# A change to a kernel

A Trainium2 kernel in raw Bass. Each change is traced through the code before it is run; then its result is given, and at the end why.

## The inputs

From the reference program:

~~~python
D_MODEL = 1024
BATCH = 1
SEQ = 256
DEPTH = 2
HEAD_DIM = 64
BRANCH_WIDTH = 512
N_BRANCH = 4
SSM_HEADS = 8
SSM_HEAD_DIM = 64
SSM_INNER = SSM_HEADS * SSM_HEAD_DIM
SSM_GROUPS = 2
SSM_STATE = 128
SSM_CONV = 4
SSM_CHUNK = 256
SSM_CONV_CH = SSM_INNER + 2 * SSM_GROUPS * SSM_STATE
FOX_HEADS = 8
MOBA_HEADS = 8
MOBA_BLOCK = 256
MOBA_TOPK = 3
MOBA_Q_BLOCK = 64
DSA_HEADS = 8
IDX_HEADS = 4
IDX_DIM = 64
DSA_TOPK = 256
Q_BLOCK = 128
ROPE_THETA = 10000.0
FFN_HIDDEN = -(-8 * D_MODEL // (3 * 256)) * 256
EPS = 1e-6
IN_SPLITS = (
    SSM_INNER, SSM_INNER, SSM_GROUPS * SSM_STATE, SSM_GROUPS * SSM_STATE, SSM_HEADS,
    FOX_HEADS * HEAD_DIM, FOX_HEADS * HEAD_DIM, FOX_HEADS * HEAD_DIM, FOX_HEADS,
    MOBA_HEADS * HEAD_DIM, MOBA_HEADS * HEAD_DIM, MOBA_HEADS * HEAD_DIM,
    DSA_HEADS * HEAD_DIM, DSA_HEADS * HEAD_DIM, DSA_HEADS * HEAD_DIM,
    IDX_HEADS * IDX_DIM, IDX_DIM, IDX_HEADS,
)
D_IN = sum(IN_SPLITS)
MEM_LEN = 256
NORM_EPS = 1e-6
def setup_inputs(seed=0):
    out = dict(first_inputs(seed))
    for name, value in second_inputs(seed + 1).items():
        if name != "x":
            out[name + "_2"] = value
    return out
def setup_inputs(seed=0):
    import zlib
    import numpy as np
    out = dict(_drawn_inputs(seed))
    spreads = {}
    factors = {'b_gate': 4.061,
     'mla_norm_q_2': 8.0,
     'mla_norm_kv_2': 5.012,
     'sg_ln_g_2': 3.588,
     'sg_ln_b_2': 8.0,
     'gla_b_gate_2': 5.486,
     'gla_norm_2': 2.746,
     'dn_norm_2': 3.48,
     'norm_xattn_2': 8.0,
     'norm_mem_2': 5.727}
    for name, (base, spread) in spreads.items():
        noise = np.random.default_rng([zlib.crc32(name.encode()), seed]).standard_normal(out[name].shape)
        drawn = base * np.exp(spread * noise) if base else spread * noise
        out[name] = jnp.asarray(drawn.astype(out[name].dtype))
    for name, factor in factors.items():
        out[name] = (out[name] * factor).astype(out[name].dtype)
    return out
~~~

## The kernel

This version passes the check below. Parts that the changes do not touch are left out, as marked.

~~~python
from contextlib import ExitStack
from dataclasses import dataclass
import numpy as np
import concourse.bass as bass
from concourse import mybir
F32 = mybir.dt.float32
F32R = mybir.dt.float32r
BF16 = mybir.dt.bfloat16
I32 = mybir.dt.int32
U32 = mybir.dt.uint32
ALU = mybir.AluOpType
ACT = mybir.ActivationFunctionType
AX_X = mybir.AxisListType.X
P = 128
SEQ = 256
NT = SEQ // P
D = 1024
KD = D // P
# ... lines 19 to 22 left out
C_ID, C_U, C_MT, C_MQ, N_CONST = 0, 128, 640, 768, 896
# ... lines 24 to 90 left out
class Counting:
    def __init__(self, engine, done):
        self.engine, self.done = engine, done
    def wait_ge(self, sem, n):
        self.engine.wait_ge(sem, n + self.done[sem.name])
    def wait_for(self, sem, n):
        self.engine.wait_ge(sem, n)
    def dma_start(self, *args):
        return self.engine.dma_start(*args)
def earlier(n_first, n_second):
    return {name: n_first * GAINED_1.get(name, 0) + n_second * GAINED_2.get(name, 0)
# ... lines 102 to 114 stand in the diff
}
GAINED_2 = {
    "ix_ps": 14,
    "gpost_in": 16, "par_in": 112, "sgw_in": 16, "w_small": 48,
    "small_in": 112, "rope_ps": 32, "mem_in": 16, "par_ps": 1, "tr_ps": 16, "cq_ps": 2, "cq_used": 1, "full": 42, "half_used": 10,
# ... lines 120 to 137 left out
IN1 = [(0, 512, []), (0, 512, []), (2568, 512, []), (2568, 512, [])]
# ... lines 139 to 162 left out
N_IN1 = len(IN1)
FEW = [(0, 6416, 68), (68, 1516, 28), (96, 3056, 32)]
H_FEW, H_XBC = 4, 5
ROWS_1 = (19, 24)
C_IW, C_DT, C_FF = 64, 88, 120
N_GATE1 = 16
N_PARTS1 = N_IN1 + N_GATE1 + 12 + HID1 // 128 + KH1 // 2
ROPE = [("iqk", 0, 2, 9, 16, 12), ("iqk", 2, 1, 4, 16, 12), ("mq", 0, 2, 14, 21, 17), ("mq", 2, 2, 15, 22, 18),
# ... lines 171 to 179 stand in the diff
SPLITS = 4
HIDDEN = 3
SCRATCH = 256
BASE = 29056 - 16384 + SCRATCH
def first_block(nc, ctx, sems, n_chain, ps, x, x_in, con, con_in, con_bf, bfc, start, a):
    place = [BASE]
    def at(name, shape, dt=F32, offset=None):
        size = int(np.prod(shape[1:])) * (2 if dt == BF16 else 4)
        if offset is None:
            offset = place[0]
            place[0] = (offset + size + 31) // 32 * 32
        return nc.alloc_sbuf_tensor_at("a_" + name, shape, dt, offset=offset)
# ... lines 192 to 195 left out
    ident = con[:, C_ID:C_ID + P]
# ... lines 197 to 205 left out
    nlo, nhi = nsp[:, :, 0:SEQ], nsp[:, :, SEQ:2 * SEQ]
    base = place[0]
    gates = at("gates", [P, 32, SEQ])
# ... lines 209 to 215 left out
    base = place[0]
    ys = at("ys", [P, 4, 4, SEQ])
    rl = at("rl", [P, 4, 384], offset=base + 8192)
    hhi, hlo = (at(n, [P, HIDDEN, 2 * SEQ], F32R, offset=base + i * 6144) for i, n in enumerate(("hhi", "hlo")))
    swap0 = at("swap0", [P, 2, SEQ], offset=base + 14336)
# ... lines 221 to 227 stand in the diff
    sc8 = at("sc8", [P, 8, 384], offset=base + 4096)
    ahi, alo = (at(n, [P, 4, SEQ], F32R, offset=base + i * 4096) for i, n in enumerate(("ahi", "alo")))
    gpost2 = at("gpost2", [P, D], offset=base + 8192)
    probs = at("probs", [P, 8, SEQ])
    xm = probs[:, :, :].rearrange("p (t a) b -> p t (a b)", t=NT)
    base = place[0]
# ... lines 234 to 237 left out
    base = place[0]
    z = at("z", [P, NT, W1])
    gpost1 = at("gpost1", [P, D], offset=base)
    ffg = at("ffg", [P, 2, 2 * SEQ], offset=base)
    rt = at("rt", [P, 2, SEQ])
    par, parT = at("par", [NPAR1, P]), at("parT", [P, NPAR1])
# ... lines 244 to 252 left out
    pen = at("pen", [P, 384], BF16)
    top8 = at("top8", [P, 8])
# ... lines 255 to 263 stand in the diff
    isct = [isc[:, 0:P], isc[:, P:3 * P]]
    pent = [pen[:, 0:P], pen[:, P:3 * P]]
    rlt = [rl[:, :, 0:P], rl[:, :, P:3 * P]]
    con1_in = sem("con1_in")
    swap_in = [sem("sgw_in"), sem("w_small")]
    par_in, small_in, gpost_in = sem("par_in"), sem("small_in"), sem("gpost_in")
    landed = [sem(f"landed{i}") for i in range(SLOTS)]
    hi_ok, lo_ok = sem("hi_ok"), sem("lo_ok")
    full, free_a, free_v = (sem(n) for n in ("full", "free_a", "free_v"))
    par_ps, par_ok = sem("par_ps"), sem("par_ok")
    ssq_ok, ms_ok, msq_ok, rstd_ok = sem("ssq_ok"), sem("ms_ok"), sem("msq_ok"), sem("rstd_ok")
    xn_ok, x_ok, tr_ps, nhi_ok, nlo_ok = (sem(n) for n in ("xn_ok", "x_ok", "tr_ps", "nhi_ok", "nlo_ok"))
    silu_ok, init_ok, pad_ok = (sem(n) for n in ("silu_ok", "init_ok", "pad_ok"))
    few_ps, spv, spe, rope_ok = (sem(n) for n in ("few_ps", "spv", "spe", "rope_ok"))
    lcat_ok, cum_ps, cum_ok = sem("lcat_ok"), sem("cum_ps"), sem("cum_ok")
    cb_ps, cb_ok, xs_ps, xs_ok = sem("cb_ps"), sem("cb_ok"), sem("xs_ps"), sem("xs_ok")
    dec_ps, dec_ok, sc_ok = sem("dec_ps"), sem("dec_ok"), sem("sc_ok")
    y_ps, yt_ok, yt_ps, yt_out = sem("y_ps"), sem("yt_ok"), sem("yt_ps"), sem("yt_out")
# ... lines 282 to 284 left out
    ix_ps, ix_rl, isc_ok, pen_ok = (sem(n) for n in ("ix_ps", "ix_rl", "isc_ok", "pen_ok"))
    qk_ps, mx_ok, ex_ok, pt_ps = sem("qk_ps"), sem("mx_ok"), sem("ex_ok"), sem("pt_ps")
    pt_a, pt_v, pn_ok, o_ps, ot_ok = (sem(n) for n in ("pt_a", "pt_v", "pn_ok", "o_ps", "ot_ok"))
    sig_ok, yh_ok, yl_ok = sem("sig_ok"), sem("yh_ok"), sem("yl_ok")
    pr_ps, pr_free, mg_ok, mh_ok, ml_ok = (sem(n) for n in ("pr_ps", "pr_free", "mg_ok", "mh_ok", "ml_ok"))
    out_used, mix_ps, half_used = sem("out_used"), sem("mix_ps"), sem("half_used")
# ... lines 291 to 296 stand in the diff
        return src[bass.ds(l, 1), r:r + k * P, :].rearrange("a (k p) c -> p (a k) c", p=P)
    def branch_rows(l, n, j):
        return a["w_branch"][bass.ds(l, 1), n].rearrange("a (k p) c -> p (a k) c", p=P)[:, :, 512 * j:512 * j + 512]
    H_GATE = N_IN1
    H_BR = H_GATE + N_GATE1
    H_OUT = H_BR + 8
    H_FIN = H_OUT + 4
    H_DN = H_FIN + 2 * (HID1 // 256)
    H_END = H_DN + KH1 // 2
    parts = [(4, 512, lambda l, c=c, r=r: rows(a["w_in"], l, 4 * P * r, 4)[:, :, c:c + 512])
# ... lines 307 to 313 stand in the diff
              for j in range(2) for r in range(2)]
    parts += [(8, 256, lambda l, c=c, j=j: cols(a["w_ffn_in"], l, HID1 * j + 256 * c, 256))
              for c in range(2, HID1 // 256) for j in range(2)]
    parts += [(2, D, lambda l, i=i: rows(a["w_ffn_out"], l, 2 * i * P, 2)) for i in range(KH1 // 2)]
# ... lines 318 to 324 left out
    def high(l, h):
        return held(whi, SPLITS, l, h)
    def low(l, h):
        return held(wlo, SLOTS, l, h)
    order = []
    order += [("lead", name, t) for _, name in LEAD for t in range(NT)]
    for i in range(4, N_IN1 + N_GATE1):
        order += [("in", i, n) for n in range(len(IN1[i][2]))] if i < N_IN1 else [("gate", i - N_IN1)]
# ... lines 333 to 348 stand in the diff
        return buf[:, i % HIDDEN, :].rearrange("p (k c) -> p k c", k=2)
    def ends(l):
        at_ = lambda sem, n: (sem, n + earlier(l, 0)[sem.name])
        return Ends(used=[at_(*used[h]) for h in range(H_END - SLOTS, H_END - 1)] + [at_(dn_ps, 2)],
                    x=[at_(x_ok, 3), at_(x_ok, 4)], hidden=at_(hs_ok, KH1 // 2))
    def source_of(h, l):
        return parts[h][2](l)
    def gain_row(sp_):
# ... lines 357 to 368 stand in the diff
            sp_.dma_start(par[row:row + n, :], src).then_inc(par_in, 16)
            row += n
    def sync(sp_, l, prior, following):
        sp_ = Counting(sp_, earlier(l, 0))
        for h, (k, c, source) in enumerate(parts):
            if h >= SLOTS:
                sp_.wait_ge(*used[h - SLOTS])
            elif prior is not None:
                sp_.wait_for(*prior.used[h])
# ... lines 378 to 392 left out
            for r, (name, at_, n, src, issued, _) in enumerate(ROPE):
                if issued == h:
                    t, to = dst[name][:, at_:at_ + n, :], (swap0, swap1)[r % 2][:, 0:n, :]
                    sp_.wait_ge(*freed[unit["in", src, 0]])
                    if r >= 2:
                        sp_.wait_ge(free_v, r - 1)
                    for q in range(4):
                        of = q ^ 1 if n == 2 else (q ^ 1) % 2
                        sp_.dma_start(to[32 * q:32 * q + 32], t[32 * of:32 * of + 32]).then_inc(swap_in[r % 2], 16)
                    if n == 1:
                        sp_.dma_start(iqf[64:128, 3:4, :], iqf[0:64, 2:3, :]).then_inc(swap_in[r % 2], 16)
            if h == H_FEW:
                for to, c, n in FEW:
                    sp_.dma_start(raw(l, h)[:, :, to:to + n], cols(a["w_in"], l, c, n)
                                  ).then_inc(landed[number(l, h) % SLOTS], 16)
            else:
                sp_.dma_start(raw(l, h), source(l)).then_inc(landed[number(l, h) % SLOTS], 16)
            if h == 3:
# ... lines 411 to 426 stand in the diff
        act.wait_for(init_ok, 1)
        act.wait_for(*ready)
        nc.scalar.activation(dump[:, t, :], x[:, t, :], ACT.Square, accum_out=ssq[:, 0, t:t + 1]).then_inc(in_ms, 1)
        act.wait_ge(in_ms, 2 * t + 1)
        nc.scalar.activation(msq[:, 0, t:t + 1], ssq[:, 0, t:t + 1], ACT.Identity, bias=eps[:, 0:1], scale=1.0 / D
# ... lines 432 to 437 left out
    def scaled(e, t, gain):
        for c in (slice(0, D // 2), slice(D // 2, D)):
            nc.vector.scalar_tensor_tensor(xm[:, t, c], x[:, t, c], rstd[:, e, t:t + 1], gain[:, c], ALU.mult, ALU.mult
                                           ).then_inc(xn_ok, 1)
# ... lines 442 to 479 left out
    def tensor(pe, l, prior, following):
        T = nc.tensor
        pe = Counting(pe, earlier(l, 0))
        def bank(key):
            u = unit[key]
            if u >= 2:
                pe.wait_ge(*freed[u - 2])
            return ps[:, u % 2, :]
# ... lines 488 to 490 left out
        def block_of(out, h, c, m=None):
            for k in range(KD):
                for n, (w, x_) in enumerate(triple(h)):
                    mm = T.matmul(out, w[:, k, c:c + P], x_[:, k, :], start=k == 0 and n == 0,
                                  stop=k == KD - 1 and n == 2)
                if m is not None:
                    between(h, m, k)
            return mm
# ... lines 499 to 573 left out
        def value_rows(i):
# ... lines 575 to 577 left out
            for t in range(NT):
# ... lines 579 to 588 left out
                if i > first:
                    mm.then_inc(full, 1)
                elif t == 1:
                    mm.then_inc(half_used, 1)
        def in_fill(i):
# ... lines 594 to 596 left out
            pe.wait_ge(lo_ok, i + 1)
            for n, (kind, c, size, _, _) in enumerate(IN1[i][2]):
                b = bank(("in", i, n))
                for m in range(size):
                    if m == 1:
# ... lines 602 to 613 stand in the diff
                mm = T.transpose(ps[:, 2, t * P:(t + 1) * P], iqf[:, 2, t * P:(t + 1) * P], ident)
            mm.then_inc(few_ps, 1)
        def cumulate():
            pe.wait_ge(lcat_ok, 1)
# ... lines 618 to 623 left out
            mm.then_inc(cum_ps, 1)
        def state_scores():
            pe.wait_ge(cum_ok, 1)
# ... lines 627 to 755 left out
        def mid(i):
            if i == 12:
                state_scores()
            if i == 17:
                scan_out()
            for n in range(6):
                if i == Q_STEP[n] + 3:
                    pv(n)
                if i == Q_STEP[n] + 2:
                    p_turn(n)
                if i == Q_STEP[n]:
                    qk(n)
        def after(i):
            if i == 5:
                few_turn()
            if i == 10:
                cumulate()
            if i == 16:
                index_scores()
            if i == 19:
                y_turn()
        if prior is None:
            pe.wait_for(init_ok, 1)
            pe.wait_ge(gpost_in, 16)
# ... lines 780 to 786 left out
            pe.wait_for(con_bf, 3)
# ... lines 788 to 814 stand in the diff
            if t == 0:
                pe.wait_ge(lo_ok, h + 1)
                pe.wait_ge(ml_ok, i + 1)
            hi, lo = high(l, h), low(l, h)
            for kk in range(2):
                k = 2 * i + kk
                if i == 3 and t == 1 and kk == 1:
                    turn_tile(pe.engine, l, 1, 0)
                for half in range(2):
                    for j, (x_, w) in enumerate(((nlo, hi), (nhi, lo), (nhi, hi))):
                        mm = T.matmul(ps[:, 2 * t + half, :], x_[:, k, t * P:(t + 1) * P],
                                      w[:, kk, half * 512:(half + 1) * 512],
                                      start=k == 0 and j == 0, stop=k == KD - 1 and j == 2)
            if i == 3:
                mm.then_inc(mix_ps, 1)
            elif t == 1:
# ... lines 831 to 836 stand in the diff
        def ffn_rows(j, t):
            h = H_FIN + j
            hi, lo = high(l, h), low(l, h)
            if t == 0:
                pe.wait_ge(lo_ok, h + 1)
            if j < 2:
                pe.wait_ge(nlo_ok, 4 + 2 * t + j + 1)
# ... lines 844 to 848 left out
            if t == 1:
                mm.then_inc(half_used, 1)
        def hidden_turn(t):
            pe.wait_ge(mg_ok, 13 + t)
# ... lines 853 to 921 left out
    def scalar(act, l, prior, following):
        S = nc.scalar
        act = Counting(act, earlier(l, 0))
        def hi(h):
            if h < H_END:
                split_hi(act.engine, l, h, prior)
            elif following is not None:
                following.split_hi(act.engine, following.layer, h - H_END, ends(l))
        def squares(e, t, src):
            S.activation(dump[:, t, :], src, ACT.Square, accum_out=ssq[:, e, t:t + 1]).then_inc(ssq_ok, 1)
            n_ssq[0] += 1
            act.wait_ge(ssq_ok, n_ssq[0])
            S.activation(msq[:, e, t:t + 1], ssq[:, e, t:t + 1], ACT.Identity, bias=eps[:, 0:1], scale=1.0 / D
                         ).then_inc(ms_ok, 1)
        n_ssq = [0]
        def evict_lead(n):
            act.wait_ge(full, n + 1)
            S.copy((z, fv)[n // 2][:, n % 2, :], ps[:, n, :]).then_inc(free_a, 1)
        def evict(i):
            for n, (kind, c, size, name, at_) in enumerate(IN1[i][2]):
                u = unit["in", i, n]
                act.wait_ge(full, filled["in", i, n])
                b = ps[:, u % 2, :]
                if kind == "F":
                    ins = S.activation(dst[name][:, at_:at_ + size, :], b[:, 0:size * SEQ].rearrange(
                        "p (a b) -> p a b", a=size), ACT.Copy, scale=QSCALE.get(name, 1.0))
# ... lines 948 to 961 stand in the diff
                act.wait_ge(dec_ps, h + 1)
                S.activation(sc8[:, h, 0:SEQ], ps[:, 4 + j, 0:SEQ], ACT.Exp, bias=ncum[:, 0, h:h + 1])
                S.activation(sc8[:, h, SEQ:384], ps[:, 4 + j, SEQ:384], ACT.Exp,
                             bias=ncum[:, 1, h:h + 1]).then_inc(dec_ok, 1)
        def relus():
            act.wait_ge(ix_ps, 1)
            for t in range(NT):
                w = P * (t + 1)
                for j in range(2):
                    src = ps[:, 4 + 2 * j:6 + 2 * j, t * P:t * P + w]
# ... lines 972 to 980 left out
        def exps(n, half):
# ... lines 982 to 989 left out
            for s in range(4 * half, 4 * half + 4):
                ins = S.activation(probs[:, s, 0:w], L[:, s, 0:w], ACT.Exp,
                                   bias=nmx[:, n % 2, s:s + 1], accum_out=rsum[:, n % 2, s:s + 1])
            ins.then_inc(ex_ok, 1)
        def p_out(n):
# ... lines 995 to 1000 left out
            S.copy(pT[:, 0:4, 0:w], L[:, 0:4, 0:w]).then_inc(pt_a, 1)
# ... lines 1002 to 1010 left out
        def branch_hi(n):
            if n >= 2:
# ... lines 1013 to 1020 stand in the diff
            square_in(act.engine, l, 0, x_in[0])
            act.wait_for(first_in, 16)
            S.copy(high(l, 0)[:, 0:2, :], raw(l, 0)[:, 0:2, :]).then_inc(first_hi, 1)
            act.wait_for(landed[0], 16)
            S.copy(high(l, 0)[:, 2:4, :], raw(l, 0)[:, 2:4, :]).then_inc(hi_ok, 1)
# ... lines 1026 to 1031 left out
        for i in range(1, H_BR):
# ... lines 1033 to 1037 left out
            if i == 5:
                act.wait_ge(par_ok, 1)
            if 5 <= i <= N_IN1:
                if i - 1 == 22:
# ... lines 1042 to 1054 stand in the diff
                evict(i - 1)
            if i == 10:
                act.wait_ge(pad_ok, 2)
                S.activation(xbc[:, :, :], xbc[:, :, :], ACT.Silu).then_inc(silu_ok, 1)
                act.wait_ge(*freed[unit["lead", "z", 1]])
                S.activation(z[:, :, :], z[:, :, :], ACT.Silu).then_inc(silu_ok, 1)
            if i == 8:
                act.wait_ge(spv, 1)
                S.activation(sp[:, 2, :], sp[:, 1, :], ACT.Exp, scale=-1.0).then_inc(spe, 1)
                act.wait_ge(small_in, 64)
                S.activation(asg[:, 0:8], small[:, 1, :], ACT.Exp).then_inc(spe, 1)
            if i == 9:
                act.wait_ge(spv, 2)
                S.activation(sp[:, 4, :], sp[:, 3, :], ACT.Ln).then_inc(spe, 1)
            if i == 13:
                act.wait_ge(cb_ps, 1)
                S.copy(cb[:, :, :], ps[:, 2:4, 0:384]).then_inc(cb_ok, 1)
# ... lines 1072 to 1079 left out
            for n in range(6):
# ... lines 1081 to 1083 left out
                    exps(n, 1)
                if i == Q_STEP[n] + 2:
# ... lines 1086 to 1113 stand in the diff
            squares(2, t, ps[:, 2 * t:2 * t + 2, :].rearrange("p a b -> p (a b)"))
        def x_squares(t):
# ... lines 1116 to 1126 left out
        x_squares(1)
        hi(H_FIN + 3)
# ... lines 1129 to 1146 stand in the diff
                c = (i - 1 - H_FIN) // 2
                act.wait_ge(gate_sum, c - 1)
                S.activation(ffg[:, c % 2, :], ffg[:, c % 2, :], ACT.Silu).then_inc(fg_free, 1)
# ... lines 1150 to 1152 left out
            if 0 <= q < KH1 // 2:
                act.wait_ge(fu_free, q + 1)
                if q >= HIDDEN:
                    act.wait_ge(*used[H_DN + q - HIDDEN])
                S.copy(hidden_of(hhi, q), hid[:, 2 * q:2 * q + 2, :]).then_inc(hh_ok, 1)
# ... lines 1158 to 1193 left out
    def vector(dve, l, prior, following):
        V = nc.vector
# ... lines 1196 to 1200 left out
        def lo(h):
            if h < H_END:
                split_lo(dve.engine, l, h)
            elif following is not None:
                following.split_lo(dve.engine, following.layer, h - H_END)
# ... lines 1206 to 1369 left out
        def branch_lo(n):
            dve.wait_ge(yh_ok, n + 1)
# ... lines 1372 to 1398 stand in the diff
            dve.wait_for(first_hi, 1)
            V.tensor_tensor(low(l, 0)[:, 0:2, :], raw(l, 0)[:, 0:2, :], high(l, 0)[:, 0:2, :].bitcast(F32),
# ... lines 1401 to 1403 left out
            V.tensor_tensor(low(l, 0)[:, 2:4, :], raw(l, 0)[:, 2:4, :], high(l, 0)[:, 2:4, :].bitcast(F32),
                            ALU.subtract).then_inc(lo_ok, 1)
# ... lines 1406 to 1410 left out
        V.memset(xbcp[:, :, 0:3], 0.0).then_inc(pad_ok, 1)
        for i in range(2, H_BR):
# ... lines 1413 to 1463 left out
            if 27 <= i <= 30:
# ... lines 1465 to 1470 stand in the diff
                branch_lo(1)
        for i in range(H_BR, H_OUT):
            j = 2 * (i - H_BR)
# ... lines 1474 to 1479 stand in the diff
                branch_lo(3)
            gated(j)
            if i == H_OUT - 1:
# ... lines 1483 to 1492 stand in the diff
            if t == 1:
# ... lines 1494 to 1497 left out
        for i in range(H_FIN + 2, H_END - 1):
# ... lines 1499 to 1505 stand in the diff
            for t in range(NT):
# ... lines 1507 to 1515 left out
            if H_FIN + 4 < i <= H_DN and (i - H_FIN) % 2 == 0:
# ... lines 1517 to 1521 left out
                dve.wait_ge(fg_free, c + 1)
# ... lines 1523 to 1597 left out
def second_block(nc, ctx, sems, n_chain, ps, x, con, bfc, a, y):
    place = [BASE]
    def at(name, shape, dt=F32, offset=None):
        size = int(np.prod(shape[1:])) * (2 if dt == BF16 else 4)
        if offset is None:
            offset = place[0]
            place[0] = (offset + size + 31) // 32 * 32
        return nc.alloc_sbuf_tensor_at("b_" + name, shape, dt, offset=offset)
# ... lines 1606 to 1611 left out
    ident = con[:, C_ID:C_ID + P]
# ... lines 1613 to 1622 left out
    nlo, nhi = nsp[:, :, 0:SEQ], nsp[:, :, SEQ:2 * SEQ]
# ... lines 1624 to 1631 left out
    par, parT = at("par", [NPAR2, P]), at("parT", [P, NPAR2])
# ... lines 1633 to 1638 left out
    base = top - 12288 - 16384 - 32768
    merged = at("merged", [P, NT, D], offset=base)
    qT = at("qT", [MLA_D, 5, SEQ], offset=base)
    cT = at("cT", [P, 3, SEQ], offset=base + 5120)
    gates = at("gates", [P, 2, NT, D], offset=base + 8192)
# ... lines 1644 to 1672 left out
    base = top - 12288 - 16384
    qA = at("qA", [P, 4, P], offset=base)
    xm = probs[:, :, :].rearrange("p (t a) b -> p t (a b)", t=NT)
    base = base + 8192
# ... lines 1677 to 1679 left out
    base = place[0]
# ... lines 1681 to 1694 left out
    par_in, sgw_in, small_in, w_in_, mem_in = (sem(n) for n in ("par_in", "sgw_in", "small_in", "w_small", "mem_in"))
    landed = [sem(f"landed{i}") for i in range(SLOTS)]
    hi_ok, lo_ok, dch = sem("hi_ok"), sem("lo_ok"), sem("dch")
    cq_used, cq_ps, cq_out, full, free_a, free_v = (
        sem(n) for n in ("cq_used", "cq_ps", "cq_out", "full", "free_a", "free_v"))
    par_ps, sgw_ps, par_ok, wsT_ok, pad_ok = (sem(n) for n in ("par_ps", "sgw_ps", "par_ok", "wsT_ok", "pad_ok"))
    ssq_ok, ms_ok, msq_ok, rstd_ok, xn_ok, x_ok = (
        sem(n) for n in ("ssq_ok", "ms_ok", "msq_ok", "rstd_ok", "xn_ok", "x_ok"))
    tr_ps, nhi_ok, nlo_ok = sem("tr_ps"), sem("nhi_ok"), sem("nlo_ok")
    cn_ok, ct_ps, ct_ok, up_q, mq_ok = (sem(n) for n in ("cn_ok", "ct_ps", "ct_ok", "up_q", "mq_ok"))
    few_ps, spv, spe, lcat_ok, beta_ok = (sem(n) for n in ("few_ps", "spv", "spe", "lcat_ok", "beta_ok"))
# ... lines 1706 to 1710 left out
    cum_ps, df_ok, le_ok, lev_ok = sem("cum_ps"), sem("df_ok"), sem("le_ok"), sem("lev_ok")
# ... lines 1712 to 1714 left out
    cum_ok, eg_ok, dec_ps, dec_ok, lt_ok = (sem(n) for n in ("cum_ok", "eg_ok", "dec_ps", "dec_ok", "lt_ok"))
# ... lines 1716 to 1720 left out
    turn_ps, yh_ok, yl_ok, sig_ok = sem("turn_ps"), sem("yh_ok"), sem("yl_ok"), sem("sig_ok")
    pr_free, mg_ok, mh_ok, ml_ok = sem("pr_free"), sem("mg_ok"), sem("mh_ok"), sem("ml_ok")
    out_used, res_ps, r2_ok, half_used = sem("out_used"), sem("res_ps"), sem("r2_ok"), sem("half_used")
    mg_turned = sem("yt_ps")
# ... lines 1725 to 1727 left out
    up_ps, up_free, hs_ok, hh_ok, hl_ok, dn_used = (
        sem(n) for n in ("up_ps", "up_free", "hs_ok", "hh_ok", "hl_ok", "dn_used"))
    sum_a = sem("ix_ps")
    in_ms, in_rs, gpost_in = sem("in_ms"), sem("in_rs"), sem("gpost_in")
    fin_in, y_ok, y_done = sem("fin_in"), sem("y_ok"), sem("y_done")
    out_sq, out_ms, out_rs = sem("out_sq"), sem("out_ms"), sem("out_rs")
    def cols(src, l, c, n):
        return src[bass.ds(l, 1), :, c:c + n].rearrange("a (k p) c -> p (a k) c", p=P)
    def rows(src, l, r, k, c=None):
        src = src[bass.ds(l, 1), r:r + k * P, :] if c is None else src[bass.ds(l, 1), r:r + k * P, 0:c]
        return src.rearrange("a (k p) c -> p (a k) c", p=P)
    parts = [(4, 384, lambda l, i=i: rows(a["w_in_2"], l, 4 * P * i, 4, 384)) for i in range(2)]
# ... lines 1740 to 1773 left out
    def high(l, h):
        return held(whi, SPLITS, l, h)
    def low(l, h):
        return held(wlo, SLOTS, l, h)
# ... lines 1778 to 1786 left out
        elif h not in GATE_AT:
# ... lines 1788 to 1790 left out
    unit = {key: n for n, key in enumerate(order)}
    freed, n_freed = [], {free_a.name: 0, free_v.name: 0, pr_free.name: 0}
# ... lines 1793 to 1796 left out
    filled = {key: n + 1 for n, key in enumerate(key for key in order if key[0] != "turn")}
    used = [(cq_used, 1), (cq_ps, 2)]
# ... lines 1799 to 1802 left out
        elif h in BRANCH_AT:
            used += [(full, filled["br", BRANCH_AT[h], 3])]
        elif h not in GATE_AT:
# ... lines 1806 to 1833 left out
        return Ends(used=[at_(*used[h]) for h in range(H_END2 - SLOTS, H_END2 - 1)] + [at_(res_ps, 6)],
                    x=[at_(x_ok, 5), at_(x_ok, 6)], hidden=at_(hl_ok, KH2 // 2))
# ... lines 1836 to 1857 left out
        V = nc.vector
# ... lines 1859 to 1883 left out
        sp_ = Counting(sp_, earlier(DEPTH, l))
# ... lines 1885 to 1993 left out
        T = nc.tensor
        pe = Counting(pe, earlier(DEPTH, l))
        def bank(key):
            n = unit[key]
            if n >= 2:
                pe.wait_ge(*freed[n - 2])
            return ps[:, n % 2, :]
# ... lines 2001 to 2092 left out
        def gate_rows(h):
            g, r = GATE_AT[h]
            hi, lo = both(h)
            pe.wait_ge(lo_ok, h + 1)
            for t in range(NT):
                if t:
                    mid(h)
                b = bank(("gate", g, t))
                for kk in range(4):
                    k = 4 * r + kk
                    for j, (x_, w) in enumerate(((nlo, hi), (nhi, lo), (nhi, hi))):
                        mm = T.matmul(b, x_[:, k, t * P:(t + 1) * P], w[:, kk, :],
                                      start=k == 0 and j == 0, stop=k == KD - 1 and j == 2)
                if r:
                    mm.then_inc(full, 1)
            if not r:
                mm.then_inc(half_used, 1)
# ... lines 2110 to 2127 left out
        def merged_turn(half):
            pe.wait_ge(mg_ok, 10 + 2 * half)
            for m in (2 * half, 2 * half + 1):
                for i in range(2):
                    for t in range(NT):
                        c = (2 * m + i) * P
                        mm = T.transpose(ps[:, 4 + m, i * SEQ + t * P:i * SEQ + (t + 1) * P],
                                         merged[:, t, c:c + P], ident)
                mm.then_inc(mg_turned, 1)
# ... lines 2137 to 2402 left out
        def mid(h):
            if h == 10:
                squared_norms()
            if h == 13:
                pv()
            if h in TURN2 and h < 19:
                b_turn(TURN2[h])
            if h == 13:
                for j in range(4):
                    gla_level(j)
            if h == 14:
                for j in range(4, 7):
                    gla_level(j)
            if h == 15:
                for j in range(7, 9):
                    gla_level(j)
            if h == 16:
                gla_out()
            if h == 17:
                kv_turn()
            if h == 18:
                key_products()
            if h == 19:
                first_inverse()
            if 20 <= h <= 25:
                solve_y(h - 19)
                if h > 20:
                    inverse_turn(h - 19)
            if h in TURN2 and h >= 19:
                b_turn(TURN2[h])
            if h == 26:
                solution(0)
            if h == 27:
                state_products()
            if h == 28:
                delta_out()
            if h == 30:
                b_turn(3)
        def after(h):
            if h == 3:
                sg_turn()
            if h == 4:
                few_turn()
                c_turn()
            if h == 6:
                mla_up()
            if h == 8:
                cumulate()
            if h == 11:
                p_turn()
            if h == 12:
                spatial_mix()
            if h == 16:
                decay_rows()
            if 20 <= h <= 25:
                solve_z(h - 19)
            if h == 26:
                state()
            if h == 27:
                solution(1)
# ... lines 2463 to 2497 left out
        hi, lo = both(DZ)
# ... lines 2499 to 2643 left out
        def hi(h):
            if h < H_END2:
                split_hi(act.engine, l, h, prior)
            elif following is not None:
                following.split_hi(act.engine, following.layer, h - H_END2, ends(l))
# ... lines 2649 to 2677 left out
        def evict_gate(g, func):
            for t in range(NT):
                act.wait_ge(full, filled["gate", g, t])
                A.activation(gates[:, g // 2 % 2, t, g % 2 * 512:g % 2 * 512 + 512], ps[:, unit["gate", g, t] % 2, :], func
                             ).then_inc(free_a, 1)
# ... lines 2683 to 2955 left out
        V = nc.vector
# ... lines 2957 to 2961 left out
        def lo(h):
            if h < H_END2:
                split_lo(dve.engine, l, h)
            elif following is not None:
                following.split_lo(dve.engine, following.layer, h - H_END2)
# ... lines 2967 to 3512 left out
def build(nc, a, y):
    with ExitStack() as ctx:
        ps = ctx.enter_context(nc.psum_tensor("ps", [P, 8, 512], F32))
        x = ctx.enter_context(nc.sbuf_tensor("x", [P, NT, D], F32))
        con = ctx.enter_context(nc.sbuf_tensor("con", [P, N_CONST], F32))
# ... lines 3518 to 3582 left out
~~~

## The check

Each version is built for the chip and then run in the instruction-level simulator with its race detector on. The run must end, and the outputs must be finite and agree with the reference within bounds. A version can fail by a data race, a semaphore race, a deadlock, NaN or inf, wrong values, a read of memory that it has not written, or a refusal by the build. The simulator fills memory that was never written with NaN and refuses most reads of bytes that still belong to an earlier tile.

## Change 1, to the kernel above

~~~diff
--- before.py
+++ after.py
@@ -102,13 +102,13 @@
             for name in {*GAINED_1, *GAINED_2}}
 GAINED_1 = {
     "wk_ps": 18, "wk_free": 9, "qv_ps": 9,
-    "gpost_in": 64, "par_in": 64, "small_in": 64, "sgw_in": 320,
-    "w_small": 336, "tr_ps": 8, "full": 42, "half_used": 36, "par_ps": 1, "few_ps": 1, "cum_ps": 1, "cb_ps": 1,
+    "gpost_in": 64, "par_in": 48, "small_in": 96, "sgw_in": 320,
+    "w_small": 368, "tr_ps": 8, "full": 42, "half_used": 44, "par_ps": 1, "few_ps": 1, "cum_ps": 5, "cb_ps": 1,
     "xs_ps": 1, "dec_ps": 8, "ix_ps": 1, "y_ps": 1, "qk_ps": 12, "yt_ps": 4, "pt_ps": 6, "o_ps": 6, "pr_ps": 16,
     "out_used": 3, "mix_ps": 2, "dn_ps": 2, "in_ms": 4, "hi_ok": 87, "nhi_ok": 8, "free_a": 42, "spe": 3,
     "silu_ok": 2, "cb_ok": 1, "dec_ok": 8, "ix_rl": 1, "ex_ok": 12, "yt_out": 1, "pt_a": 6, "ot_ok": 6,
-    "sig_ok": 2, "yh_ok": 4, "mh_ok": 4, "ssq_ok": 6, "ms_ok": 6, "fg_free": 11, "hh_ok": 11, "xn_ok": 8,
-    "nlo_ok": 8, "lo_ok": 87, "pad_ok": 2, "par_ok": 1, "spv": 2, "lcat_ok": 1, "cum_ok": 2, "free_v": 10,
+    "sig_ok": 4, "yh_ok": 4, "mh_ok": 4, "ssq_ok": 6, "ms_ok": 6, "fg_free": 11, "hh_ok": 11, "xn_ok": 8,
+    "nlo_ok": 8, "lo_ok": 87, "pad_ok": 2, "par_ok": 1, "spv": 2, "lcat_ok": 5, "cum_ok": 2, "free_v": 10,
     "rope_ok": 10, "xs_ok": 1, "sc_ok": 2, "msq_ok": 1, "mx_ok": 12, "yt_ok": 1, "pn_ok": 12, "pt_v": 6,
     "isc_ok": 1, "pen_ok": 2, "yl_ok": 4, "pr_free": 16, "mg_ok": 14, "ml_ok": 4, "x_ok": 4, "fu_free": 11,
     "hs_ok": 11, "in_rs": 2, "rstd_ok": 7
@@ -171,9 +171,10 @@
         ("mk", 0, 2, 17, 24, 20), ("mk", 2, 2, 18, 25, 21), ("dk", 0, 2, 16, 27, 23), ("dk", 2, 2, 21, 28, 24),
         ("dq", 0, 2, 22, 30, 26), ("dq", 2, 2, 23, 31, 27)]
 QSCALE = {"fq": 0.125, "mq": 0.125, "dq": 0.125}
-PCW, PCB, PSN, PBG, NPAR1 = 0, 32, 40, 44, 76
+PCW, PCB, PSN, NPAR1 = 0, 32, 40, 44
 Q_STEP = [18, 21, 24, 27, 30, 33]
 GATE_SLOT = (8, 24, 0, 16)
+GATE_BANK = (0, 1, 3)
 SUM_BANK = ((2, 4), (0, 6))
 SLOTS = 7
 PART = 8 * 256
@@ -221,7 +222,7 @@
     base = place[0]
     fq, dk, fv = at("fq", [P, 4, SEQ]), at("dk", [P, 4, SEQ]), at("fv", [P, NT, W1])
     dq, dv = fq, fv
-    merged = at("merged", [P, KD, SEQ], offset=base)
+    merged = at("merged", [P, NT, D], offset=base)
     gpre1, gpre2 = at("gpre1", [P, D], offset=base), at("gpre2", [P, D], offset=base + 8192)
     base = place[0]
     mq, mk, mv = at("mq", [P, 4, SEQ]), at("mk", [P, 4, SEQ]), at("mv", [P, NT, W1])
@@ -255,9 +256,10 @@
     nmx, rsum, rinv = at("nmx", [P, 2, 8]), at("rsum", [P, 2, 8]), at("rinv", [P, 8])
     ssq, msq, rstd = (at(n, [P, 5, 4]) for n in ("ssq", "msq", "rstd"))
     nhalf = at("nhalf", [P, 4])
-    ikz = at("ikz", [P, 2, SEQ])
     eps = at("eps", [P, 1])
-    swap1 = at("swap1", [P, 2, SEQ])
+    spare = at("spare", [P, 4, SEQ])
+    ikz, swap1 = spare[:, 0:2, :], spare[:, 2:4, :]
+    gate_bias = [z[:, :, :].rearrange("p t c -> p (t c)"), spare[:, :, :].rearrange("p a b -> p (a b)")]
     assert place[0] <= 229344, place[0]
     dst = dict(xbc=xbcp[:, :, 3:SEQ + 3], iqk=iqf, fk=fk, few=iqf[:, 2:3, :],
                fq=fq, fv=fv, mq=mq, mk=mk, mv=mv, dq=dq, dk=dk, dv=dv, z=z)
@@ -291,6 +293,8 @@
     fg_free, fu_free, hh_ok, hs_ok, dn_ps = (sem(n) for n in ("fg_free", "fu_free", "hh_ok", "hs_ok", "dn_ps"))
     sum_a, gate_sum, up_sum = sem("wk_ps"), sem("wk_free"), sem("qv_ps")
     dch = sem("dch")
+    bias_in, biased, mg_turned = [small_in, swap_in[1]], lcat_ok, cum_ps
+    BIAS_BEFORE = (64, 336)
     def cols(src, l, c, n):
         return src[bass.ds(l, 1), :, c:c + n].rearrange("a (k p) c -> p (a k) c", p=P)
     def rows(src, l, r, k):
@@ -307,7 +311,8 @@
              for c, _ in LEAD for r in range(2)]
     parts += [(4, 512, lambda l, c=c, r=does[0][2]: rows(a["w_in"], l, 4 * P * r, 4)[:, :, c:c + 512]) if n == 512
               else (8, n, lambda l, c=c, n=n: cols(a["w_in"], l, c, n)) for c, n, does in IN1[4:]]
-    parts += [(8, 256, lambda l, c=c: cols(a["w_gate"], l, 256 * c, 256)) for c in range(N_GATE1)]
+    parts += [(4, 512, lambda l, c=c, r=r: rows(a["w_gate"], l, 4 * P * r, 4)[:, :, 512 * c:512 * c + 512])
+              for c in range(N_GATE1 // 2) for r in range(2)]
     parts += [(4, 512, lambda l, n=n, j=j: branch_rows(l, n, j)) for n in range(4) for j in range(2)]
     parts += [(2, D, lambda l, i=i: rows(a["w_out"], l, 2 * i * P, 2)) for i in range(4)]
     parts += [(4, 512, lambda l, j=j, r=r: rows(a["w_ffn_in"], l, 4 * P * r, 4)[:, :, HID1 * j:HID1 * j + 512])
@@ -333,16 +338,18 @@
     unit = {key: u for u, key in enumerate(order)}
     freed = [(free_a, n + 1) for n in range(len(order))]
     filled = {key: n + 1 for n, key in enumerate(order)}
-    def last_fill(i):
-        return filled["in", i, len(IN1[i][2]) - 1] if i < N_IN1 else filled["gate", i - N_IN1]
     used = [(half_used, 1), (full, 2), (half_used, 2), (full, 4)]
-    used += [(half_used, 3 + ROWS_1.index(i)) if i in ROWS_1 else (full, last_fill(i)) for i in range(4, H_BR)]
+    used += [(half_used, 3 + ROWS_1.index(i)) if i in ROWS_1 else (full, filled["in", i, len(IN1[i][2]) - 1])
+             for i in range(4, N_IN1)]
+    used += [(full, filled["gate", g]) if g % 2 else (half_used, 5 + g // 2) for g in range(N_GATE1)]
     used += [(pr_ps, 4 * n + 2 * j + 2) for n in range(4) for j in range(2)]
     used += [(out_used, i + 1) for i in range(3)] + [(mix_ps, 2)]
-    used += [(half_used, i + 5) for i in range(H_END - H_FIN)]
+    used += [(half_used, i + 5 + N_GATE1 // 2) for i in range(H_END - H_FIN)]
     ATT = [(fq, fk, fv, 1), (mq, mk, mv, 2), (dq, dk, dv, 3)]
     L = ps[:, 4:8, :].rearrange("p b (s w) -> p (b s) w", s=2)
     ybuf = [(ahi, alo), (bhi, blo)]
+    def gates_of(n):
+        return gates[:, GATE_SLOT[n]:GATE_SLOT[n] + 8, :].rearrange("p (t a) b -> p t (a b)", t=NT)
     def slot(h):
         return h // 4 * 4 + h % 2 * 2 + h % 4 // 2
     def hidden_of(buf, i):
@@ -357,12 +364,15 @@
         sp_.dma_start(gpre1[0:1, :], a["norm_mix_pre"][0:1, :]).then_inc(gpost_in, 16)
     def gain_in(sp_, l):
         sp_.dma_start(gpre1[:, :], a["norm_mix_pre"][bass.ds(l, 1)].broadcast_to([P, D])).then_inc(gpost_in, 16)
+    def gate_bias_in(sp_, l, n):
+        sp_.dma_start(gate_bias[n % 2], a["b_gate"][bass.ds(l, 1), n * D:(n + 1) * D].broadcast_to([P, D])
+                      ).then_inc(bias_in[n % 2], 16)
     def params(sp_, l):
         if l:
             Counting(sp_, earlier(l - 1, 0)).wait_ge(par_ps, 1)
             gain_in(sp_, l)
         row = 0
-        for name, n in (("conv_w", 32), ("conv_b", 8), ("ssm_norm", 4), ("b_gate", 32)):
+        for name, n in (("conv_w", 32), ("conv_b", 8), ("ssm_norm", 4)):
             src = a[name][bass.ds(l, 1)]
             src = src.rearrange("a j (k p) -> (a j k) p", p=P) if name == "conv_w" else \
                 src.rearrange("a (k p) -> (a k) p", p=P)
@@ -411,16 +421,31 @@
                 for i, name in enumerate(("dt_bias", "a_log", "d_skip", "fox_fbias")):
                     sp_.dma_start(small[:, i, :], a[name][bass.ds(l, 1)].broadcast_to([P, 8])
                                   ).then_inc(small_in, 16)
+            if h == N_IN1 + 1:
+                sp_.wait_ge(yt_ok, 1)
+                gate_bias_in(sp_, l, 0)
+            if h == H_GATE + 13:
+                sp_.wait_ge(ix_ps, 1)
+                sp_.wait_ge(free_v, 10)
+                gate_bias_in(sp_, l, 1)
+            if h == H_GATE + 15:
+                sp_.wait_ge(biased, 2)
+                gate_bias_in(sp_, l, 2)
+            if h == H_BR + 3:
+                sp_.wait_ge(biased, 3)
+                gate_bias_in(sp_, l, 3)
+            if h == H_BR + 7:
+                sp_.wait_ge(biased, 4)
+                sp_.dma_start(gpost1[:, :], a["norm_mix_post"][bass.ds(l, 1)].broadcast_to([P, D])
+                              ).then_inc(gpost_in, 16)
             if h == H_BR + 2:
                 sp_.wait_ge(ot_ok, 6)
                 sp_.dma_start(gpre2[:, :], a["norm_ffn_pre"][bass.ds(l, 1)].broadcast_to([P, D])
                               ).then_inc(gpost_in, 16)
-                sp_.dma_start(gpost1[:, :], a["norm_mix_post"][bass.ds(l, 1)].broadcast_to([P, D])
-                              ).then_inc(gpost_in, 16)
                 sp_.dma_start(gpost2[:, :], a["norm_ffn_post"][bass.ds(l, 1)].broadcast_to([P, D])
                               ).then_inc(gpost_in, 16)
     def params_turn(pe, l, bank):
-        Counting(pe, earlier(l, 0)).wait_ge(par_in, 64)
+        Counting(pe, earlier(l, 0)).wait_ge(par_in, 48)
         nc.tensor.transpose(ps[:, bank, 0:NPAR1], par[:, :], ident[0:NPAR1, 0:NPAR1]).then_inc(par_ps, 1)
     def square_in(act, l, t, ready):
         act = Counting(act, earlier(l, 0))
@@ -602,12 +627,34 @@
                         mid(i)
                     mm = block_of(b[:, m * SEQ:(m + 1) * SEQ], i, c + m * P, m)
                 mm.then_inc(full, 1)
-        def gate(g):
-            pe.wait_ge(lo_ok, H_GATE + g + 1)
-            b = bank(("gate", g))
-            block_of(b[:, 0:SEQ], H_GATE + g, 0, 0)
-            mid(H_GATE + g)
-            block_of(b[:, SEQ:2 * SEQ], H_GATE + g, P, 1).then_inc(full, 1)
+        def gate_rows(i):
+            r, h = i % 2, H_GATE + i
+            pe.wait_ge(lo_ok, h + 1)
+            hi, lo = high(l, h), low(l, h)
+            for t in range(NT):
+                j = i - r + t
+                if t:
+                    mid(h)
+                if r == 0 and j != 2:
+                    pe.wait_ge(*freed[unit["gate", 0] + (j - 2 if j < 2 else j - 3)])
+                for kk in range(4):
+                    k = 4 * r + kk
+                    for n, (x_, w) in enumerate(((nlo, hi), (nhi, lo), (nhi, hi))):
+                        mm = T.matmul(ps[:, GATE_BANK[j % 3], :], x_[:, k, t * P:(t + 1) * P], w[:, kk, :],
+                                      start=k == 0 and n == 0, stop=k == KD - 1 and n == 2)
+                if r:
+                    mm.then_inc(full, 1)
+                elif t == 1:
+                    mm.then_inc(half_used, 1)
+        def merged_turn(half):
+            pe.wait_ge(mg_ok, 10 + 2 * half)
+            for m in (2 * half, 2 * half + 1):
+                for kk in range(2):
+                    for t in range(NT):
+                        c = (2 * m + kk) * P
+                        mm = T.transpose(ps[:, 2 + m, kk * SEQ + t * P:kk * SEQ + (t + 1) * P],
+                                         merged[:, t, c:c + P], ident)
+                mm.then_inc(mg_turned, 1)
         def few_turn():
             pe.wait_ge(*freed[unit["in", H_FEW, 0]])
             for t in range(NT):
@@ -788,27 +835,26 @@
         for i in range(4, N_IN1):
             in_fill(i)
             after(i)
-        for g in range(N_GATE1):
-            gate(g)
-            after(H_GATE + g)
+        for i in range(N_GATE1):
+            gate_rows(i)
         for n in range(4):
             yhi, ylo = ybuf[n % 2]
             for m in range(4):
-                h = H_BR + 2 * n + m // 2
+                h, t = H_BR + 2 * n + m // 2, m % 2
                 i = 4 * n + m
                 if m == 0:
                     pe.wait_ge(yl_ok, n + 1)
-                if m % 2 == 0:
+                if t == 0:
                     pe.wait_ge(lo_ok, h + 1)
+                if i == 15:
+                    merged_turn(0)
                 if i >= 4:
                     pe.wait_ge(pr_free, i - 3)
                 hi, lo = high(l, h), low(l, h)
-                for b in range(2):
-                    for k in range(4):
-                        for j, (w, x_) in enumerate(((lo, yhi), (hi, ylo), (hi, yhi))):
-                            c = (2 * (m % 2) + b) * P
-                            mm = T.matmul(ps[:, 4 + i % 4, b * SEQ:(b + 1) * SEQ], w[:, k, c:c + P], x_[:, k, :],
-                                          start=k == 0 and j == 0, stop=k == 3 and j == 2)
+                for k in range(4):
+                    for j, (x_, w) in enumerate(((ylo, hi), (yhi, lo), (yhi, hi))):
+                        mm = T.matmul(ps[:, 4 + i % 4, :], x_[:, k, t * P:(t + 1) * P], w[:, k, :],
+                                      start=k == 0 and j == 0, stop=k == 3 and j == 2)
                 mm.then_inc(pr_ps, 1)
         def out_rows(i, t):
             h = H_OUT + i
@@ -831,6 +877,7 @@
                 mm.then_inc(out_used, 1)
         out_rows(0, 0)
         out_rows(0, 1)
+        merged_turn(1)
         for t in range(NT):
             for i in range(1, 4):
                 out_rows(i, t)
@@ -948,14 +995,13 @@
                 else:
                     ins = S.copy(dst[name][:, size, :], b)
                 ins.then_inc(free_a, 1)
-        def evict_gate(g, func):
-            u = unit["gate", g]
-            act.wait_ge(full, filled["gate", g])
-            for j in range(2):
-                k, slot = 2 * g + j, GATE_SLOT[g // 4] + 2 * (g % 4) + j
-                ins = S.activation(gates[:, slot, :], ps[:, u % 2, j * SEQ:(j + 1) * SEQ], func,
-                                   bias=parT[:, PBG + k:PBG + k + 1])
-            ins.then_inc(free_a, 1)
+        def evict_gate(j):
+            act.wait_ge(full, filled["gate", j])
+            c = 512 * (j // 2 % 2)
+            S.copy(gates_of(j // 4)[:, j % 2, c:c + 512], ps[:, GATE_BANK[j % 3], :]).then_inc(free_a, 1)
+        def sigmoids(n):
+            act.wait_ge(biased, n + 2)
+            S.activation(gates_of(n), gates_of(n), ACT.Sigmoid).then_inc(sig_ok, 1)
         def decays(r):
             for j in range(4):
                 h = 4 * r + j
@@ -1013,8 +1059,8 @@
                 act.wait_ge(pr_ps, 4 * (n - 1))
             S.copy(ybuf[n % 2][0][:, :, :], ys[:, n, :, :]).then_inc(yh_ok, 1)
         def merged_hi(m):
-            act.wait_ge(mg_ok, m + 9)
-            S.copy(nhi[:, 2 * m:2 * m + 2, :], merged[:, 2 * m:2 * m + 2, :]).then_inc(mh_ok, 1)
+            act.wait_ge(mg_turned, m + 2)
+            S.copy(nhi[:, 2 * m:2 * m + 2, :], ps[:, 2 + m, :].rearrange("p (a b) -> p a b", a=2)).then_inc(mh_ok, 1)
         if prior is None:
             act.wait_for(init_ok, 1)
             S.activation(msq[:, 4, 3:4], eps[:, 0:1], ACT.Square)
@@ -1042,13 +1088,9 @@
                     act.wait_ge(qk_ps, 4)
                 if i - 1 not in ROWS_1:
                     evict(i - 1)
+            hi(i + 3)
             if i > N_IN1:
-                g = i - 1 - N_IN1
-                if g < 8:
-                    evict_gate(g, ACT.Identity)
-                else:
-                    evict_gate(g, ACT.Sigmoid)
-            hi(i + 3)
+                evict_gate(i - 1 - N_IN1)
             if i - 1 in ROWS_1:
                 if i - 1 == ROWS_1[1]:
                     act.wait_ge(o_ps, 2)
@@ -1086,28 +1128,30 @@
                     p_out(n)
                 if i == Q_STEP[n] + 4:
                     o_out(n)
-            if i == 35:
-                act.wait_ge(*freed[unit["gate", 7]])
-                for n in range(2):
-                    g = gates[:, GATE_SLOT[n]:GATE_SLOT[n] + 8, :]
-                    S.activation(g, g, ACT.Sigmoid).then_inc(sig_ok, 1)
             if i == 37:
                 branch_hi(0)
+                sigmoids(0)
             if i == 38:
                 branch_hi(1)
-        evict_gate(N_GATE1 - 1, ACT.Sigmoid)
+            if i == 39:
+                sigmoids(1)
+            if i == 41:
+                sigmoids(2)
         for i in range(H_BR, H_OUT):
             hi(i + 3)
+            if i == H_BR:
+                evict_gate(N_GATE1 - 1)
             if i == H_BR + 2:
                 branch_hi(2)
+                sigmoids(3)
             if i == H_BR + 4:
                 branch_hi(3)
             if i == H_OUT - 1:
                 merged_hi(0)
                 merged_hi(1)
+        hi(H_OUT + 3)
         merged_hi(2)
         merged_hi(3)
-        hi(H_OUT + 3)
         hi(H_FIN)
         def mix_squares(t):
             act.wait_ge(mix_ps, t + 1)
@@ -1129,18 +1173,18 @@
         hi_tile(act.engine, l, 1, 1)
         for i in range(H_FIN + 1, H_END - 2):
             if i == H_FIN + 2:
-                act.wait_ge(half_used, 6)
+                act.wait_ge(half_used, 6 + N_GATE1 // 2)
                 for t in range(NT):
                     S.activation(ffg[:, t, :], ps[:, 4 * t, :], ACT.Silu).then_inc(fg_free, 1)
             if H_FIN + 3 < i <= H_DN and (i - H_FIN) % 2:
                 c = (i - 1 - H_FIN) // 2
-                act.wait_ge(half_used, i - H_FIN + 4)
+                act.wait_ge(half_used, i - H_FIN + 4 + N_GATE1 // 2)
                 act.wait_ge(fu_free, c - 1)
                 S.copy(ffg[:, c % 2, :].rearrange("p (b q) -> p b q", b=2), corrections(SUM_BANK[c % 2][0])
                        ).then_inc(sum_a, 1)
             if H_FIN + 5 < i <= H_DN and (i - H_FIN) % 2 == 0:
                 c = (i - 2 - H_FIN) // 2
-                act.wait_ge(half_used, i - H_FIN + 4)
+                act.wait_ge(half_used, i - H_FIN + 4 + N_GATE1 // 2)
                 S.copy(hid[:, 2 * c:2 * c + 2, :], corrections(SUM_BANK[c % 2][1])).then_inc(sum_a, 1)
             hi(i + 3)
             if H_FIN + 4 < i <= H_DN and (i - H_FIN) % 2:
@@ -1372,27 +1416,32 @@
             hi_, lo_ = ybuf[n % 2]
             V.tensor_tensor(lo_[:, :, :], ys[:, n, :, :], hi_[:, :, :].bitcast(F32), ALU.subtract
                             ).then_inc(yl_ok, 1)
+        def add_gate_bias(n):
+            dve.wait_ge(*freed[unit["gate", 4 * n + 3]])
+            dve.wait_ge(bias_in[n % 2], BIAS_BEFORE[n % 2] + 16 * (n // 2 + 1))
+            V.tensor_tensor(gates_of(n), gates_of(n), gate_bias[n % 2].unsqueeze(1).broadcast_to([P, NT, D]), ALU.add
+                            ).then_inc(biased, 1)
         def gated(i):
             n, m = i // 4, i % 4
-            if m == 0 and n < 2:
+            if m == 0:
                 dve.wait_ge(sig_ok, n + 1)
-            elif m == 0:
-                dve.wait_ge(*freed[unit["gate", 4 * n + 3]])
             dve.wait_ge(pr_ps, i + 1)
-            src = ps[:, 4 + i % 4, :].rearrange("p (b c) -> p b c", b=2)
-            gt = gates[:, GATE_SLOT[n] + 2 * m:GATE_SLOT[n] + 2 * m + 2, :]
-            out = merged[:, 2 * m:2 * m + 2, :]
+            src = ps[:, 4 + i % 4, :]
+            t, c = m % 2, 512 * (m // 2)
+            gt = gates_of(n)[:, t, c:c + 512]
+            out = merged[:, t, c:c + 512]
+            product = rt[:, :, :].rearrange("p a b -> p (a b)")
             if n == 0:
                 V.tensor_tensor(out, src, gt, ALU.mult).then_inc(pr_free, 1)
                 return
             if i > 4:
                 dve.wait_ge(mg_ok, i - 4)
-            V.tensor_tensor(rt[:, :, :], src, gt, ALU.mult).then_inc(pr_free, 1)
+            V.tensor_tensor(product, src, gt, ALU.mult).then_inc(pr_free, 1)
             dve.wait_ge(pr_free, i + 1)
-            V.tensor_tensor(out, out, rt[:, :, :], ALU.add).then_inc(mg_ok, 1)
+            V.tensor_tensor(out, out, product, ALU.add).then_inc(mg_ok, 1)
         def merged_lo(m):
             dve.wait_ge(mh_ok, m + 1)
-            V.tensor_tensor(nlo[:, 2 * m:2 * m + 2, :], merged[:, 2 * m:2 * m + 2, :],
+            V.tensor_tensor(nlo[:, 2 * m:2 * m + 2, :], ps[:, 2 + m, :].rearrange("p (a b) -> p a b", a=2),
                             nhi[:, 2 * m:2 * m + 2, :].bitcast(F32), ALU.subtract).then_inc(ml_ok, 1)
         if prior is None:
             scale_in(dve.engine, l, 0)
@@ -1465,6 +1514,8 @@
                 rounds(1, 2)
             if i == 30:
                 picked(1)
+            if i in (32, 36, 40):
+                add_gate_bias((i - 32) // 4)
             if i == 37:
                 branch_lo(0)
             if i == 38:
@@ -1474,6 +1525,8 @@
             if i > H_BR:
                 gated(j - 1)
             lo(i + 2)
+            if i == H_BR + 1:
+                add_gate_bias(3)
             if i == H_BR + 2:
                 branch_lo(2)
             if i == H_BR + 4:
@@ -1483,10 +1536,11 @@
                 merged_lo(0)
                 merged_lo(1)
         gated(15)
+        for i in range(2, 4):
+            lo(H_OUT + i)
         merged_lo(2)
         merged_lo(3)
-        for i in range(2, 5):
-            lo(H_OUT + i)
+        lo(H_OUT + 4)
         dve.wait_ge(gpost_in, 64)
         for t in range(NT):
             norm_out(2, t, 2 * t + 1, 2 * t + 2, 2, gpost1)
@@ -1499,7 +1553,7 @@
             if i == H_FIN + 2:
                 lo(i + 2)
             if i == H_FIN + 4:
-                dve.wait_ge(half_used, 8)
+                dve.wait_ge(half_used, 8 + N_GATE1 // 2)
                 for t in range(NT):
                     dve.wait_ge(fg_free, t + 1)
                     V.tensor_tensor(ffg[:, t, :], ffg[:, t, :], ps[:, 4 * t + 1, :], ALU.mult).then_inc(mg_ok, 1)
~~~

### Trace

1. The diff, in its order:
   - `GAINED_1`: per-layer totals for `par_in`, `small_in`, `w_small`, `half_used`, `cum_ps`, `sig_ok`, `lcat_ok`.
   - Constants: `NPAR1` becomes 44; `GATE_BANK = (0, 1, 3)`.
   - SBUF: `merged` is token-major `[P, NT, D]`; `spare` holds `ikz` and `swap1`; `gate_bias` aliases `z` and `spare`.
   - Semaphore aliases: `biased` = `lcat_ok`, `mg_turned` = `cum_ps`, `bias_in` = `small_in` / `w_small`.
   - Gate parts become 4 row tiles x 512 columns; `used` gets eight more `half_used` entries.
   - Sync: four bias loads; `gpost1` load moved. The `par_in` wait of PE, in `params_turn`, is 48.
   - PE: `gate_rows`, `merged_turn` (banks 2 to 5), branch products with activations stationary.
   - ACT: `evict_gate`, `sigmoids`, `merged_hi` from PSUM; `hi(H_OUT + 3)` moved earlier.
   - DVE: `add_gate_bias`, `gated`, `merged_lo` from PSUM; `lo` calls moved.
   - The `half_used` waits of the FFN shift by 8.

2. Indices. `hi_ok` 87 parts = `N_IN1` + 16 + 12 + 22 + 11, so `N_IN1` = 26, `H_GATE` 26, `H_BR` 42, `H_OUT` 50, `H_FIN` 54. The `order` list has 42 entries, so `unit["gate", 0]` = 26.

3. Totals. `par_in`: three loads, 48. `small_in`: 64 + biases 0 and 2 = 96. `w_small`: 336 + 32 = 368. `cum_ps`: 1 + 4 = 5. `lcat_ok`: 1 + 4. `sig_ok`: 4. `half_used`: 36 + 8 = 44. Every changed constant agrees with the printed increments.

4. Space. `spare` is 4 x 256 x 4 = 4096 bytes, equal to the two 2048-byte tensors it replaces. `merged` stays 8192 bytes, and the parameter transposes shrink. No growth arises.

5. Do the gate banks rotate safely? j=0 writes bank 0 after `freed[24]`, j=1 bank 1 after `freed[25]`, j=3 bank 0 after gate 0, j=5 bank 3 after gate 2, j=15 bank 0 after gate 12. The first use of bank 3, at j=2, has no free wait; its earlier users are in left-out lines, so this stays undecided.

6. Do parts get released properly? Part g even releases on `half_used` 5 + g//2, after four earlier increments (two leads, two `ROWS_1`). Part g odd releases on `filled["gate", g]`, counted after t=1. Both agree with `gate_rows`. For the FFN, i + 5 + 8 starts at 13, after 12.

7. Could ACT and PE lock in the gate loop? `evict_gate(0)` at ACT i=27 needs part 27, t=0, which precedes `mid(27)` and follows `mid(26)`. `evict_gate(3)` at i=30 needs `mid(29)`, that is `p_turn(3)`; the `Q_STEP` work of ACT at i=29 comes first. `hi(i + 3)` now precedes the eviction, so splits run ahead. At the end, `evict_gate(15)` follows `hi(45)`, whose `used[41]` is a PE count needing no eviction of gate 15. No cycle shows.

8. Bias loads. Bias 0 goes to `z` at sync h=27 behind `yt_ok` 1; the last reader of `z` is left out. Bias 1 goes to `spare` at h=39 behind `ix_ps` 1 (`ikz`) and `free_v` 10 (`swap1`). DVE at i=36 needs that load, and sync h=39 needs only `used[32]`, a PE part whose `lo` ran at DVE i=30. Bias 2 waits `biased` 2 (1 from `lcat_ok` plus add 0), bias 3 waits 3. The DVE wants `small_in` 80 and 96, `w_small` 352 and 368. These are full multiples of 16, as the Trainium skill's DMA page demands in its section on why a DMA increments by 16, and each reload is behind the preceding add on its buffer. `gpost1` over `z` waits `biased` 4, so add 2 is done.

9. Sigmoids. `biased` n + 2 for n=0..3 gives 2, 3, 4, 5; adds run at DVE i=32, 36, 40 and 43. `sigmoids(2)` at ACT 41 needs DVE 40, which needs gate 11 evicted at ACT 38. `sigmoids(3)` at ACT 44 needs gate 15 evicted at 42. `gated` for each n waits `sig_ok` n + 1. These close.

10. Branch layout. With y tokens stationary, product i = 4n + 2j + t lands in bank 4 + i % 4 as tokens x 512 columns; `gated` uses t = m % 2, c = 512 * (m // 2), the same split. `product` views `rt` as 512 elements. Each takes one PSUM tensor input, which VectorE permits.

11. `merged_turn(0)` waits `mg_ok` 10, which is `gated(13)`, so columns 0..511 of both token tiles are final. It writes banks 2 and 3. Bank 3 last held gate 14, evicted before `sig_ok` 4. `merged_turn(1)` waits `mg_ok` 12, `gated(15)`, and writes banks 4 and 5, whose products 12 and 13 were read. Counts m + 2 run 2 to 5 on `cum_ps`, correct.

12. Who overwrites banks 2 and 3 next? `out_rows(0, 0)` and `out_rows(0, 1)` follow the i=15 product on PE. The target is `ps[:, 2 * t + half, :]`: for t=1, banks 2 and 3. The only waits in `out_rows(0, ·)` are `if t == 0:` with `pe.wait_ge(lo_ok, h + 1)` (51) and `pe.wait_ge(ml_ok, i + 1)` (1).

13. What does `ml_ok` 1 prove? It is raised by `merged_lo(0)`, which reads bank 2 after `merged_hi(0)`. So bank 2 is clear. Bank 3 belongs to m=1: `merged_hi(1)` on ACT and `merged_lo(1)` on DVE, both reading `ps[:, 2 + m, :]`. `merged_lo(1)` yields `ml_ok` 2, which PE awaits only in `out_rows(1, 0)`, after `out_rows(0, 1)` and `merged_turn(1)`.

14. Could another wait cover bank 3? `lo_ok` 51 is `lo(50)`, issued at DVE i=48, before `merged_lo` begins at i=49. `mg_ok` 12 would follow `merged_lo(1)` on the DVE queue, but `merged_turn(1)` waits for it only after `out_rows(0, 1)`. The twelve matmuls of `out_rows(0, 0)` merely take time. Thus the `start=True` write of bank 3 at t=1, half=1 is unordered against the ACT and DVE reads of it. The old code read `merged` from SBUF, so the same wait then guarded no PSUM.

15. Remaining tail. `hi(53)` needs `pr_ps` 16, `lo(52)` and `lo(53)` need those splits, `merged_hi(2)` needs `mg_turned` 4 from PE after `out_rows(0, 1)`, and `hi(54)` needs `out_used` 1. PE reaches each, so no deadlock.

16. Weighing: counts, values and liveness hold in the printed lines. The bank 3 overwrite lacks an ordering on every build, in both layers. If the matmuls of `out_rows(0, 0)` happen to cover the reads, the values survive, yet an ordering check should still report PE against ACT or DVE on bank 3. The Trainium skill's PSUM page asks for semaphore guards by bank and quadrant, which is absent here. The forecast is a data race.

Verdict before the run: it fails with a data race (chance of passing: 8 in 100).

### Result

The version failed with a data race.

~~~text
PsumBankConflict: PSUM bank conflict (core 0): PE WRITE(ps) and the earlier DVE READ(ps) both use PSUM bank 3, partitions 0-31, and nothing orders them: the earlier instruction is DVE instruction #302 and engine PE is only synchronized with DVE instructions through #301.
Prior Instruction I-17734 : DVE TensorTensor wait:S[mh_ok]>=2 out=[dt.float32r@a_nsp_53_set+1024:[[4096, 128], [512, 2], [1, 256]]] in=[dt.float32@ps_set+1536:[[4096, 128], [1, 512]], dt.float32@a_nsp_53_set+1280:[[4096, 128], [512, 2], [1, 256]]] op=AluOpType.subtract  update:S[ml_ok]++1
Current Instruction I-3295 :  PE Matmult out=[dt.float32@ps_set+1536:[[4096, 128], [1, 512]]] in=[dt.float32r@a_whi_52_set+4608:[[8192, 128], [1, 512]], dt.float32r@a_nsp_53_set+128:[[4096, 128], [1, 128]]] start_tensor_calc=True stop_tensor_calc=False tile_size=(128, 128) tile_position=(0, 0) 
~~~

## Trying a fix

Steps 12 to 14 found it. The DVE read is `merged_lo(1)`: `mh_ok` 2, input `ps` at 1536, bank 3, instruction #302. The PE write is `out_rows(0, 1)`, half 1. `ml_ok` 1 proves only `merged_lo(0)`, #301; `ml_ok` 2 must be awaited before tile 1.

~~~diff
--- before.py
+++ after.py
@@ -862,4 +862,6 @@
                 pe.wait_ge(lo_ok, h + 1)
                 pe.wait_ge(ml_ok, i + 1)
+            elif i == 0:
+                pe.wait_ge(ml_ok, 2)
             hi, lo = high(l, h), low(l, h)
             for kk in range(2):
~~~

`ml_ok` 2 follows the DVE read of bank 3, and that read waits for `mh_ok` 2, so the ACT read is covered too. Both need only `merged_turn(0)`, already issued, so no deadlock arises and no count changes. Banks 4 and 5 are guarded by `ml_ok` 4 in `out_rows(3, 0)`. The remaining risk is a later fault in left-out lines, such as the FFN banks or the second layer's reload of `z`, that this message hid. Chance of passing: 80 in 100.

The patched version passed the check.

The run confirms that awaiting `ml_ok` 2 orders the bank 3 write after both reads, with no deadlock and unchanged totals; the patched version was not run on a chip. The patch cures the fault and keeps the whole change. It gives up a small overlap: the first three matmuls of `out_rows(0, 1)`, which write bank 2 before the first write of bank 3, now wait for `merged_lo(1)` too. The printed code shows no other place to mend.

## Why change 1 failed

The rule is in the message and on the Trainium skill's PSUM page: guard by bank and quadrant, since the hardware does not arbitrate. Before the change `merged_hi` and `merged_lo` read `merged` from SBUF, so the wait for `ml_ok` 1 guarded no PSUM bank. On a chip a collision raises an error and can corrupt data. The twelve matmuls of `out_rows(0, 0)` and the first three of `out_rows(0, 1)` may give the reads time to finish, but nothing guarantees it (not run).

The trace in hindsight. Steps 12 to 14 decided it, and they hold. Step 5 (first use of bank 3 at j=2) and step 8 (last reader of `z`) rested on left-out lines. The patched version keeps those lines, so the simulator found no fault there; the chip remains not run. The pass also agrees with steps 7 and 15 on liveness.

To carry over. When an operand moves from SBUF into PSUM banks that a later accumulation reuses, list each bank's last readers and writers on ACT and DVE. Then check that the waits before the first write of that bank cover all of them, for every token tile.
